# A change to a kernel

A Trainium2 kernel in raw Bass. Each change is traced through the code before it is run; then its result is given, and at the end why.

## The inputs

From the reference program:

~~~python
D_MODEL = 1024
BATCH = 1
SEQ = 512
DEPTH = 2
HEAD_DIM = 64
N_HEADS_A = 8
N_HEADS_B = 8
WIDTH_A = N_HEADS_A * HEAD_DIM
WIDTH_B = N_HEADS_B * HEAD_DIM
DILATED_CONFIGS = ((128, 1), (512, 4), (2048, 16))
SEG = 128
Q_BLOCK = 128
RET_HEADS = 4
RET_QK_DIM = D_MODEL // RET_HEADS
RET_V_DIM = 2 * D_MODEL // RET_HEADS
RET_CHUNK = 128
MLP_HIDDEN = 4 * D_MODEL
RMS_EPS = 1e-6
GN_EPS = 1e-6
EVEN_IN = 3 * WIDTH_A + 3 * WIDTH_B + N_HEADS_B
ODD_IN = 6 * D_MODEL
N_EVEN = (DEPTH + 1) // 2
N_ODD = DEPTH // 2
kernel_name = "hybrid_dilated_fox_retention_trunk"
_drawn_inputs = setup_inputs
def setup_inputs(seed: int = 0) -> dict:
    key = jax.random.key(seed)
    ks = jax.random.split(key, 12)
    f32 = jnp.float32
    out_scale = (2.0 * DEPTH) ** -0.5
    def dense(k, shape, fan_in, scale=1.0):
        return jax.random.normal(k, shape, f32) * (scale * fan_in ** -0.5)
    return {
        "x": jax.random.normal(ks[0], (BATCH, SEQ, D_MODEL), f32),
        "norm_mix_g": 1.0 + 0.02 * jax.random.normal(ks[1], (DEPTH, D_MODEL), f32),
        "norm_ffn_g": 1.0 + 0.02 * jax.random.normal(ks[2], (DEPTH, D_MODEL), f32),
        "even_w_in": dense(ks[3], (N_EVEN, D_MODEL, EVEN_IN), D_MODEL),
        "even_b_f": 2.0 + 0.5 * jax.random.normal(ks[4], (N_EVEN, N_HEADS_B), f32),
        "even_w_out": dense(ks[5], (N_EVEN, WIDTH_A + WIDTH_B, D_MODEL), WIDTH_A + WIDTH_B, out_scale),
        "odd_w_in": dense(ks[6], (N_ODD, D_MODEL, ODD_IN), D_MODEL),
        "odd_w_out": dense(ks[7], (N_ODD, 2 * D_MODEL, D_MODEL), 2 * D_MODEL, out_scale),
        "ffn_w_in": dense(ks[8], (DEPTH, D_MODEL, MLP_HIDDEN), D_MODEL),
        "ffn_w_out": dense(ks[9], (DEPTH, MLP_HIDDEN, D_MODEL), MLP_HIDDEN, out_scale),
        "final_g": 1.0 + 0.02 * jax.random.normal(ks[10], (D_MODEL,), f32),
    }
def setup_inputs(seed=0):
    import zlib
    import numpy as np
    out = dict(_drawn_inputs(seed))
    spreads = {}
    factors = {'norm_mix_g': 3.677, 'norm_ffn_g': 3.289, 'final_g': 2.927}
    for name, (base, spread) in spreads.items():
        noise = np.random.default_rng([zlib.crc32(name.encode()), seed]).standard_normal(out[name].shape)
        drawn = base * np.exp(spread * noise) if base else spread * noise
        out[name] = jnp.asarray(drawn.astype(out[name].dtype))
    for name, factor in factors.items():
        out[name] = (out[name] * factor).astype(out[name].dtype)
    return out
~~~

## The kernel

This version passes the check below. Parts that the changes do not touch are left out, as marked.

~~~python
from contextlib import ExitStack
import numpy as np
import concourse.bass as bass
from concourse import mybir
F32 = mybir.dt.float32
F32R = mybir.dt.float32r
BF16 = mybir.dt.bfloat16
ALU = mybir.AluOpType
ACT = mybir.ActivationFunctionType
P = 128
S = 512
D = 1024
TT = S // P
KT = D // P
HD = 64
WA = 512
NHEAD = 16
NFOX = 8
RH = 4
HID = 4096
CHUNKS = HID // D
EPS = 1e-6
PASSES = ((0, 0), (0, 1), (1, 0))
NEG = -1e30
BIG = 3.0e38
PAN_M0 = 8
PAN_O = PAN_M0 + 4 * CHUNKS
PAN_M1 = PAN_O + 4 * RH
JOB_M0 = 4 * PAN_M0 + 1
JOB_O = JOB_M0 + 16 * CHUNKS
JOB_M1 = JOB_O + 20 * RH
AEV_M0 = 24
AEV_O = AEV_M0 + 8 * CHUNKS
AEV_M1 = AEV_O + 12 * RH
LEV_O = 16
DEV_M0 = 9
DEV_O = DEV_M0 + 8 * CHUNKS
DEV_M1 = DEV_O + 8 * RH
DEV_END = DEV_M1 + 8 * CHUNKS
E_PANELS = [("v", 0), ("qk", 0), ("qk", 1), ("qk", 2), ("v", 1), ("qk", 3), ("out", 0), ("out", 1)]
GATE_JOB = 4
GATE_COLS = 32 + NFOX
def first_bank(jobs, q):
    return 2 + q if q < 2 else (jobs + q) % 2
def e_bank(j):
    return j if j < 4 else j % 2
def e_first_job(n):
    return 4 * n + (1 if n >= 1 else 0)
def e_job_of(pair, which):
    panel = {0: 1, 1: 2, 2: 3, 3: 5}[pair // 2]
    return e_first_job(panel) + 2 * (pair % 2) + which
def e_lev(job):
    return e_aev(job) - (4 if job < e_first_job(4) else 8)
def e_aev(job):
    return job + 1 if job < GATE_JOB else job
STEPS = {7: [(0, None, None, None)],
# ... lines 57 to 72 left out
TAIL = [(None, 15, 14, 6), (None, None, 15, None), (None, None, None, 7)]
EARLY_KT = 6
WARM_UP = 15
PT_BY_SCALAR = (False, False, True)
UNITS = ((3,), (2,), (1, 0))
ORDER = (3, 2, 1, 0)
OFF = {3: 0, 2: 512, 1: 896, 0: 1152}
def pt_count(h, u):
    mine = [v for v in range(3) if PT_BY_SCALAR[v] == PT_BY_SCALAR[u]]
    return PT_BY_SCALAR[u], len(mine) * h + mine.index(u) + 1
def out_bank(j):
    return {27: 2, 28: 3}.get(j, j % 2)
def out_order(at, q):
    return (q % 2, q // 2) if isinstance(at, int) else (q // 4, q % 4)
def trunk(nc, x_in, norm_mix_g, norm_ffn_g, even_w_in, even_b_f, even_w_out, odd_w_in, odd_w_out,
# ... lines 88 to 96 left out
    with ExitStack() as ctx:
        def sb(name, shape, dt=F32):
            return ctx.enter_context(nc.sbuf_tensor(name, shape, dt))
        def sem(name):
            return ctx.enter_context(nc.semaphore(name))
        slots = [[sb(f"w_{part}{s}", [P, 8, 512], F32R) for part in ("hi", "lo")] for s in range(2)]
        raw = sb("raw", [P, 4, 2, 512])
        x_at = nc.sbuf_base
        x = sb("x", [P, TT, D])
        hT = [sb(f"hT_{part}", [P, KT, S], F32R) for part in ("hi", "lo")]
        gain = sb("gain", [P, D])
# ... lines 108 to 110 left out
        arena_r = sb("arena_r", [P, 16, S], F32R)
        x_q = nc.alloc_sbuf_tensor_at("x_q", [P, TT * D], F32R, offset=x_at)
        arena_q = nc.alloc_sbuf_tensor_at("arena_q", [P, 10752], F32R, offset=arena_at)
        arena_f = nc.alloc_sbuf_tensor_at("arena_f", [P, KT * NFOX], F32, offset=arena_r_at)
        ident = sb("ident", [P, P])
        ident_bf = sb("ident_bf", [P, P], BF16)
        causal_bf = sb("causal_bf", [P, P], BF16)
        bias_f = sb("bias_f", [NFOX, 1])
        negmax = sb("negmax", [P, 2, 4])
        den = sb("den", [P, 2, 8])
        rden = sb("rden", [P, 8])
        ssum = sb("ssum", [P, 4])
        var = sb("var", [P, 4])
        rstd = sb("rstd", [P, 4])
        half_neg = sb("half_neg", [P, 1])
        gn_stats = sb("gn_stats", [P, 4, 6])
        gn_mv = sb("gn_mv", [P, 4, 2])
        gn_var = sb("gn_var", [P, 4])
        gn_rstd = sb("gn_rstd", [P, 4])
        wf = arena_f[:, :].rearrange("p (k n) -> p k n", k=KT)
        wf_stack = arena_q[:, 4096 - GATE_COLS * KT:4096].rearrange("p (k n) -> p k n", k=KT)
        v_sb = x[:, 0:2, :].rearrange("p a (b n) -> p (a b) n", b=2)
        q_stack = arena_q[:, 0:2048].rearrange("p (s h n) -> p s h n", s=2, h=2)
        k_stack = arena_q[:, 2048:4096].rearrange("p (s h n) -> p s h n", s=2, h=2)
        k_lo = x_q[:, 2 * D:3 * D].rearrange("p (s n) -> p s n", s=2)
        ROWS = (slice(0, HD), slice(HD, P))
        prob = arena[:, 4096:6656].rearrange("p (s n) -> p s n", s=2)
        probT = arena[:, 6656:7936]
        table = arena[:, 7936:8960].rearrange("p (s n) -> p s n", s=2)
        delta = arena[:, 8960:9472]
        lncount = arena[:, 9472:9984]
        o_sb = arena[:, 9984:10496]
        gate = arena[0:NFOX, 4096:6144].rearrange("p (s n) -> p s n", s=4)
        negc = o_sb[0:NFOX, :]
        causal = table[:, 0, 0:P]
        zeros = arena[:, 10496:10752].bitcast(BF16)
        xn = arena[:, 4096:6144].rearrange("p (s n) -> p s n", s=2)
        junk = arena[:, 6656:7680]
        relu_sb = arena[:, 0:1024].rearrange("p (s n) -> p s n", s=2)
        sq_sb = arena[:, 1024:2048].rearrange("p (s n) -> p s n", s=2)
        rq_parts = arena_q[:, 0:4096].rearrange("p (a w k n) -> p a w k n", a=2, w=2, k=2)
        att_parts = arena_q[:, 4096:6656].rearrange("p (a n) -> p a n", a=2)
        att_tmp = gain[:, :].rearrange("p (s n) -> p s n", s=2)
        y_sb = arena[:, 6656:8704].rearrange("p (t n) -> p t n", t=TT)
        decay = arena[:, 8704:10752].rearrange("p (h n) -> p h n", h=RH)
        rv_parts = [arena_r[:, 8:12, :], arena_r[:, 12:16, :]]
        ATT_OFF = (0, 512, 896, 1152)
        oT = [arena_r[:, 0:8, :], arena_r[:, 8:16, :]]
        hid = oT
        yT = [arena_r[:, 0:4, :], arena_r[:, 4:8, :]]
        bank = [ctx.enter_context(nc.psum_tensor(f"bank{i}", [P, 512], F32)) for i in range(8)]
        raw_landed = [sem(f"raw_landed{c}") for c in range(4)]
        hi_split = sem("hi_split")
        lo_split = sem("lo_split")
        job_done = sem("job_done")
        aev = sem("aev")
        lev = sem("lev")
        dev = sem("dev")
        x_landed = [sem(f"x_landed{t}") for t in range(TT)]
        ident_landed = sem("ident_landed")
        const_landed = sem("const_landed")
        wf_landed = sem("wf_landed")
        gain_landed = sem("gain_landed")
        decay_landed = sem("decay_landed")
        consts_made = sem("consts_made")
        half_made = sem("half_made")
        half_square = sem("half_square")
        sum_joined = sem("sum_joined")
        zeros_made = sem("zeros_made")
        wf_hi = sem("wf_hi")
        wf_lo = sem("wf_lo")
        ss_ready = sem("ss_ready")
        var_ready = sem("var_ready")
        rstd_ready = sem("rstd_ready")
        xn_ready = sem("xn_ready")
        xnT_done = sem("xnT_done")
        hT_hi = sem("hT_hi")
        hT_lo = sem("hT_lo")
        gate_low = sem("gate_low")
        gate_abs = sem("gate_abs")
        gate_min = sem("gate_min")
        gate_exp = sem("gate_exp")
        gate_ln = sem("gate_ln")
        negc_ready = sem("negc_ready")
        negc_saved = sem("negc_saved")
        table_tmp = sem("table_tmp")
        table_ready = sem("table_ready")
        bias_landed = [sem(f"bias_landed{i}") for i in range(2)]
        score_done = sem("score_done")
        logit_ready = sem("logit_ready")
        prob_ready = sem("prob_ready")
# ... lines 202 to 230 left out
        def _(sp):
            def load_x(t):
                sp.dma_start(x[:, t, :], x_tiles[t]).then_inc(x_landed[t], 16)
            def quarter(n, c, srcs):
                if not (isinstance(n, int) and n == 0):
                    sp.wait_ge(lo_split, 4 * n + c - 3)
                for e, src in enumerate(srcs):
                    dst = raw[:, c, e, :]
                    if len(src.shape) == 3:
                        dst = dst.rearrange("p (w n) -> p w n", w=2)
                    sp.dma_start(dst, src).then_inc(raw_landed[c], 16)
            def plain(w, r0, c0):
                return [w[bass.ds(r0 + P * k, P), bass.ds(c0, 512)] for k in range(KT)]
            def query_key(w, c0, width):
                return [w[P * k:P * k + P, bass.ds(c0, 2 * width)].rearrange("p (w n) -> p w n", w=2)[:, :, 0:256]
                        for k in range(KT)]
            def panel(n, srcs):
                for c in range(4):
                    quarter(n, c, srcs[2 * c:2 * c + 2])
            def e_panel(n):
                kind, i = E_PANELS[n]
                if kind == "v":
                    return plain(w_even, 0, 3 * WA * i + 2 * WA)
                if kind == "qk":
                    return query_key(w_even, 3 * WA * (i // 2) + 256 * (i % 2), WA)
                return plain(w_eout, 0, 512 * i)
            load_x(0)
            sp.dma_start(ident[:, :], c_ident).then_inc(ident_landed, 16)
            first = e_panel(0)
            quarter(0, 0, first[0:2])
            quarter(0, 1, first[2:4])
            load_x(1)
            for c in range(2, 4):
                quarter(0, c, first[2 * c:2 * c + 2])
            load_x(2)
            load_x(3)
            with nc.allow_non_contiguous_dma(reason="eight biases, one a partition"):
                for dst, src in ((causal, c_causal), (delta, c_delta), (lncount, c_lncount),
                                 (bias_f[:, :], even_b_f.rearrange("a f -> f a"))):
                    sp.dma_start(dst, src).then_inc(const_landed, 16)
            sp.dma_start(wf[:, :, :], w_even[:, 6 * WA:6 * WA + NFOX].rearrange("(k p) n -> p k n", p=P)
                         ).then_inc(wf_landed, 16)
            for n in range(1, PAN_M0):
                panel(n, e_panel(n))
            sp.wait_ge(pv_done, NHEAD)
            for t in range(3):
                load_x(t)
            def mlp(layer, base, c):
                w1, w2 = ffn_w_in[layer], ffn_w_out[layer]
                for e in range(2):
                    panel(base + 4 * c + e, plain(w1, 0, 1024 * c + 512 * e))
                for e in range(2):
                    panel(base + 4 * c + 2 + e, plain(w2, 1024 * c, 512 * e))
            with sp.Fori(0, CHUNKS) as c:
                mlp(0, PAN_M0, c)
            def head_qk(h):
                v = w_odd[:, 0:2 * D].rearrange("r (w n) -> r w n", w=2)
                return [v[P * k:P * k + P, :, bass.ds(256 * h, 256)] for k in range(KT)]
            def head_out(h):
                return [w_oout[bass.ds(512 * h + P * c, P), 512 * f:512 * f + 512] for c in range(4) for f in range(2)]
            panel(PAN_O, head_qk(0))
            panel(PAN_O + 1, plain(w_odd, 0, 2 * D))
            panel(PAN_O + 2, plain(w_odd, 0, 4 * D))
            with sp.Fori(1, RH) as h:
                panel(PAN_O - 1 + 4 * h, head_qk(h))
                panel(PAN_O + 4 * h, plain(w_odd, 0, 2 * D + 512 * h))
                panel(PAN_O + 1 + 4 * h, plain(w_odd, 0, 4 * D + 512 * h))
                panel(PAN_O + 2 + 4 * h, head_out(h - 1))
            panel(PAN_O + 15, head_out(RH - 1))
            with sp.Fori(0, CHUNKS) as c:
                mlp(1, PAN_M1, c)
            for t in range(TT - 1):
                sp.wait_ge(xn_ready, 16 + t + 1)
                sp.dma_start(out_tiles[t], xn[:, t % 2, :]).then_inc(out_saved[t % 2], 16)
            for f in range(2):
                half = slice(512 * f, 512 * f + 512)
                sp.wait_ge(xn_ready, 16 + TT + f)
                sp.dma_start(out_tiles[TT - 1][:, half], xn[:, 1, half]).then_inc(out_saved[1], 16)
            sp.wait_ge(out_saved[0], 16 * 2)
            sp.wait_ge(out_saved[1], 16 * 3)
        @block.tensor
        def _(pe):
            def job(parity, stat, mov, slot_waits, kts=KT, first=None):
                for k in range(kts):
                    slot_waits(k)
                    for n, (a, b) in enumerate(PASSES):
                        mm = pe.matmul(bank[parity][:, :] if first is None else bank[parity][0:first, :],
                                       stat(k, a), mov(k, b),
                                       start=(k == 0 and n == 0), stop=(k == kts - 1 and n == 2))
                mm.then_inc(job_done, 1)
            def nowait(k):
                pass
            def quarter_wait(n):
                def w(k):
                    if k % 2 == 0:
                        pe.wait_ge(lo_split, 4 * n + k // 2 + 1)
                return w
            def turn_xn(norm, t):
                pe.wait_ge(xn_ready, 4 * norm + t + 1)
                for b in range(2):
                    if t >= 2:
                        pe.wait_ge(hT_lo, 8 * norm + 2 * (t - 2) + b + 1)
                    dst = bank[4 + 2 * (t % 2) + b]
                    for k in range(4):
                        mm = pe.transpose(dst[:, P * k:P * k + P],
                                          xn[:, t % 2, P * (4 * b + k):P * (4 * b + k) + P], ident[:, :])
                    mm.then_inc(xnT_done, 1)
            def first_panel(norm, n, slot):
                w = slots[slot]
                jobs, devs = {1: (JOB_M0, DEV_M0), 2: (JOB_O, DEV_O), 3: (JOB_M1, DEV_M1)}[norm]
                turn_xn(norm, 2)
                for half in range(2):
                    pe.wait_ge(hT_lo, 8 * norm + 4 * half + 4)
                    for q in range(4):
                        if half == 0 and q == 2:
                            turn_xn(norm, 3)
                            pe.wait_ge(dev, devs)
                        dst = bank[first_bank(jobs, q)]
                        c = 256 * half
                        for k in range(KT):
                            if half == 0 and q == 0 and k % 2 == 0:
                                pe.wait_ge(lo_split, 4 * n + k // 2 + 1)
                            for i, (a, b) in enumerate(PASSES):
                                mm = pe.matmul(dst[:, c:c + 256], w[a][:, k, P * q:P * q + P],
                                               hT[b][:, k, c:c + 256],
                                               start=(k == 0 and i == 0), stop=(k == KT - 1 and i == 2))
                        if half == 1:
                            mm.then_inc(job_done, 1)
            def keep_busy(count):
                for _ in range(count):
                    pe.matmul(bank[3][:, :], zeros[:, 0:P], zeros, start=True, stop=True)
            pe.wait_ge(zeros_made, 1)
            keep_busy(WARM_UP)
            pe.wait_ge(ident_landed, 16)
            def scores_unit(h, u):
                q = 3 * h + u
                ready = ((4 * h - 1), 4 * h, 4 * h + 1)[u]
                if ready > 0:
                    pe.wait_ge(logit_ready, ready)
                if u == 0:
                    pe.wait_ge(lev, e_lev(e_job_of(h // 2, 1)))
                dst = bank[2 + q % 2]
                col = 0
                own, head, st = ROWS[h % 2], h % 2, (h // 2) % 2
                fox = h >= 8
                if h == 8 and u == 0:
                    pe.wait_ge(consts_made, 2)
                for tb in UNITS[u]:
                    n = P * (tb + 1)
                    tokens = slice(P * tb, P * tb + P)
                    pe.matmul(dst[:, col:col + n], q_stack[:, st, head, tokens], k_stack[:, st, head, 0:n],
                              start=True, stop=False)
                    mm = pe.matmul(dst[:, col:col + n], q_stack[own, st, head, tokens], k_lo[own, st, 0:n],
                                   start=False, stop=not fox)
                    if fox:
                        mm = pe.matmul(dst[:, col + n - P:col + n], ident_bf[:, :], causal_bf[:, :],
                                       start=False, stop=True)
                    col += n
                mm.then_inc(score_done, 1)
            def pt_wait(h, u):
                by_scalar, count = pt_count(h, u)
                pe.wait_ge(pt_s if by_scalar else pt_v, count)
            def turn_prob(h, u):
                q = 3 * h + u
                pe.wait_ge(prob_ready, 4 * h + (1, 2, 4)[u])
                if q >= 2:
                    pt_wait((q - 2) // 3, (q - 2) % 3)
                dst = bank[4 + q % 2]
                col = 0
                for tb in UNITS[u]:
                    for s in range(tb + 1):
                        mm = pe.transpose(dst[:, col:col + P], prob[:, h % 2, OFF[tb] + P * s:OFF[tb] + P * s + P],
                                          ident[:, :])
                        col += P
                mm.then_inc(ptT_done, 1)
            def gather_values(h):
                if h % 2 == 0 and h >= 2:
                    pe.wait_ge(o_norm, h // 2)
                pe.wait_ge(aev, e_aev(e_first_job(0 if h < 8 else 4) + 3))
                for u in range(3):
                    pt_wait(h, u)
                    for tb in UNITS[u]:
                        for s in range(tb + 1):
                            c = P * tb + HD * (h % 2)
                            o = OFF[tb] + P * s
                            mm = pe.matmul(bank[6][:, c:c + HD], probT[:, o:o + P],
                                           v_sb[:, s, HD * (h % 8):HD * (h % 8) + HD],
                                           start=(s == 0), stop=(s == tb))
                mm.then_inc(pv_done, 1)
            def turn_output(pair):
                pe.wait_ge(o_norm, pair + 1)
                if pair:
                    pe.wait_ge(oT_lo, pair)
                for t in range(TT):
                    mm = pe.transpose(bank[7][:, P * t:P * t + P], o_sb[:, P * t:P * t + P], ident[:, :])
                mm.then_inc(oT_done, 1)
            def out_part(j, ks):
                n = 6 + (j - e_first_job(6)) // 4
# ... lines 429 to 437 left out
                if ks[-1] == KT - 1:
                    mm.then_inc(job_done, 1)
            def e_job_free(j):
                if j < 2:
                    return
                p = {29: 25, 30: 26}.get(j, j - 2)
                if p == GATE_JOB:
                    pe.wait_ge(dev, 1)
                elif p < 4 or 17 <= p < 21:
                    pe.wait_ge(aev, e_aev(p))
                elif p < 25:
                    pe.wait_ge(lev, e_lev(p))
                else:
                    pe.wait_ge(dev, 1 + p - 24)
            def value_part(q, c):
                pe.wait_ge(lo_split, c + 1)
                pe.wait_ge(hT_lo, 2 * q + 1 + c // 2)
                w = slots[0]
                for k in (2 * c, 2 * c + 1):
                    for i, (a, b) in enumerate(PASSES):
                        mm = pe.matmul(bank[e_bank(q)][:, :], hT[a][:, k, P * q:P * q + P], w[b][:, k, :],
                                       start=(k == 0 and i == 0), stop=(k == KT - 1 and i == 2))
                if c == 3:
                    mm.then_inc(job_done, 1)
            turn_xn(0, 0)
            keep_busy(WARM_UP // 2)
# ... lines 464 to 473 left out
            def project(j, k, stat, mov):
                if k == 0:
                    e_job_free(j)
                for i, (a, b) in enumerate(PASSES):
                    mm = pe.matmul(bank[e_bank(j)][:, :], stat(k, a), mov(k, b), start=(k == 0 and i == 0),
                                   stop=(k == KT - 1 and i == 2))
                if k == KT - 1:
                    mm.then_inc(job_done, 1)
            pe.wait_ge(wf_lo, 1)
            e_job_free(GATE_JOB)
            for k in range(KT):
                mm = pe.matmul(bank[GATE_JOB % 2][0:GATE_COLS, :], wf_stack[:, k, :], hT[0][:, k, :],
                               start=(k == 0), stop=(k == KT - 1))
                if k < KT - 1:
                    for kk in (k, KT - 1) if k == 0 else (k,):
                        pe.matmul(bank[GATE_JOB % 2][0:NFOX, :], wf_stack[:, kk, 0:NFOX], hT[1][:, kk, :],
                                  start=False, stop=False)
            mm.then_inc(job_done, 1)
            def k_tile(j, k):
                n = (j - 1) // 4
# ... lines 494 to 508 left out
            def attention(h, g, v, pair, n):
                u, what = n // 3, n % 3
                if n == 9:
                    if pair is not None:
                        turn_output(pair)
                elif what == 0 and h is not None:
                    scores_unit(h, u)
                elif what == 1 and u == 0 and v is not None:
                    gather_values(v)
                elif what == 2 and g is not None:
                    turn_prob(g, u)
            def beside(steps, jobs_k):
                pieces = 10 * len(steps)
                for i, (j, k) in enumerate(jobs_k):
                    k_tile(j, k)
                    for n in range(i * pieces // len(jobs_k), (i + 1) * pieces // len(jobs_k)):
                        attention(*steps[n // 10], n % 10)
# ... lines 526 to 537 left out
            for j in range(29, 33):
                e_job_free(j)
                out_part(j, range(KT))
                if j in (30, 31):
                    turn_xn(1, j - 30)
            def mlp(c, pan, jobs, avs, dvs, first=None, last=None):
                if first is not None:
                    first_panel(first, pan, 0)
                for j in range(0 if first is None else 4, 8):
                    w = slots[j // 4]
                    if j < 2:
                        pe.wait_ge(dev, dvs + 8 * c - 1 + j)
                    else:
                        pe.wait_ge(aev, avs + 8 * c + j - 1)
                    waits = quarter_wait(pan + 4 * c + j // 4) if j % 4 == 0 else nowait
                    col = P * (j % 4)
                    job((jobs + j) % 2, lambda k, a: w[a][:, k, col:col + P], lambda k, b: hT[b][:, k, :], waits)
                for q in range(8):
                    w = slots[q // 4]
                    if q < 2:
                        pe.wait_ge(aev, avs + 8 * c + 7 + q)
                    else:
                        pe.wait_ge(dev, dvs + 8 * c + q - 1)
                    waits = quarter_wait(pan + 4 * c + 2 + q // 4) if q % 4 == 0 else nowait
                    def both(k, waits=waits, q=q):
                        waits(k)
                        if q == 0:
                            pe.wait_ge(hid_lo, (avs_hid[jobs]) + 8 * c + k + 1)
                    t = q % 4
                    job((jobs + q) % 2, lambda k, a: hid[a][:, k, P * t:P * t + P], lambda k, b: w[b][:, k, :], both)
                    if last is not None and q in (5, 6):
                        turn_xn(last, q - 5)
# ... lines 570 to 594 left out
            def r_qk(h, n, s):
                w = slots[s]
                for q in range(4):
                    r_free(h, "qk", q)
                    job((JOB_O + q) % 2, lambda k, a: w[a][:, k, P * q:P * q + P], lambda k, b: hT[b][:, k, :],
                        quarter_wait(n) if q == 0 else nowait)
            def r_vg(h, n, s, stage):
                w = slots[s]
                for q in range(4):
                    r_free(h, stage, q)
                    job((JOB_O + q) % 2, lambda k, a: hT[a][:, k, P * q:P * q + P], lambda k, b: w[b][:, k, :],
                        quarter_wait(n) if q == 0 else nowait)
            def r_scores(h):
                for s in range(4):
# ... lines 609 to 613 left out
                    for k in range(2):
                        for i, (a, b) in enumerate(PASSES):
                            mm = pe.matmul(bank[2 + s % 2][:, 0:n], rq_parts[:, a, 1, k, P * s:P * s + P],
                                           rq_parts[:, b, 0, k, S - n:S],
                                           start=(k == 0 and i == 0), stop=(k == 1 and i == 2))
                    mm.then_inc(rs_done, 1)
            def r_values(h):
                pe.wait_ge(lev, LEV_O + 8 * h + 8)
                for t in range(4):
                    pe.wait_ge(att_ready, 4 * h + t + 1)
                    if not (isinstance(h, int) and h == 0):
                        pe.wait_ge(yT_lo, 4 * h - 3 + t)
                    for s in range(t + 1):
                        o = ATT_OFF[s] + P * (t - s)
                        for i, (a, b) in enumerate(PASSES):
                            mm = pe.matmul(bank[4 + t][:, :], att_parts[:, a, o:o + P], rv_parts[b][:, s, :],
                                           start=(s == 0 and i == 0), stop=(s == t and i == 2))
                    mm.then_inc(ro_done, 1)
            def r_turn(h):
                for k in range(4):
                    for t in range(4):
                        if k == 0:
                            pe.wait_ge(y_ready, 4 * h + t + 1)
                        mm = pe.transpose(bank[4 + k][:, P * t:P * t + P], y_sb[:, t, P * k:P * k + P], ident[:, :])
                    mm.then_inc(yT_done, 1)
            def r_out(h, n, s, at):
                w = [slots[s][b][:, :, :].rearrange("p (k f) n -> p k (f n)", f=2) for b in range(2)]
# ... lines 641 to 643 left out
                    def waits(k, q=q):
                        if q == 0:
                            pe.wait_ge(lo_split, 4 * n + k + 1)
                            pe.wait_ge(yT_lo, 4 * h + k + 1)
# ... lines 648 to 670 left out
        def _(act):
            def split(n, c, slot, first_job=None):
                if first_job is not None:
                    act.wait_ge(job_done, first_job)
                act.wait_ge(raw_landed[c], 32 * n + 32)
                nc.scalar.activation(slots[slot][0][:, 2 * c:2 * c + 2, :], raw[:, c], ACT.Copy).then_inc(hi_split, 1)
# ... lines 677 to 689 left out
            def hT_parts(norm, t):
                for b in range(2):
                    act.wait_ge(xnT_done, 8 * norm + 2 * t + b + 1)
                    nc.scalar.activation(hT[0][:, 4 * b:4 * b + 4, P * t:P * t + P],
                                         bank[4 + 2 * (t % 2) + b][:, :].rearrange("p (k n) -> p k n", k=4),
                                         ACT.Copy).then_inc(hT_hi, 1)
# ... lines 696 to 725 left out
            def exps(h, tbs):
                for tb in tbs:
                    c = ORDER.index(tb)
                    act.wait_ge(logit_ready, 4 * h + c + 1)
                    n = P * (tb + 1)
                    v = prob[:, h % 2, OFF[tb]:OFF[tb] + n]
                    pair, k = h // 2, 2 * tb + h % 2
                    nc.scalar.activation(v, v, ACT.Exp, bias=negmax[:, h % 2, c:c + 1], scale=-1.0,
                                         accum_out=den[:, pair % 2, k:k + 1]).then_inc(prob_ready, 1)
            def output_hi(pair):
                act.wait_ge(oT_done, pair + 1)
                nc.scalar.activation(oT[0][:, pair, :], bank[7][:, :], ACT.Copy).then_inc(oT_hi, 1)
            def copy_turned(g, u):
                act.wait_ge(ptT_done, 3 * g + u + 1)
                o, n = OFF[UNITS[u][0]], (512, 384, 384)[u]
                nc.scalar.activation(probT[:, o:o + n], bank[4 + (3 * g + u) % 2][:, 0:n],
                                     ACT.Copy).then_inc(pt_s, 1)
            def step(h, g, v, pair):
                for u in range(3):
                    if h is not None:
                        exps(h, UNITS[u])
                    if g is not None and PT_BY_SCALAR[u]:
                        copy_turned(g, u)
                if pair is not None:
                    output_hi(pair)
            for n, (kind, i) in enumerate(E_PANELS):
                for q in range(4):
# ... lines 753 to 762 left out
                    if kind == "qk":
# ... lines 764 to 768 left out
                        for head, own in enumerate(ROWS):
# ... lines 770 to 772 left out
                            else:
                                for rows in ROWS:
                                    last = nc.scalar.activation(k_stack[rows, st, head, :], src[own, :], ACT.Copy)
                        last.then_inc(aev, 1)
                    for st in STEPS.get(j, []):
                        step(*st)
# ... lines 779 to 786 left out
                if n == 5:
                    for st in TAIL:
                        step(*st)
            def mlp(c, pan, jobs, hids, last=False, first=False):
                for j in range(8):
                    parity = first_bank(jobs, j) if first else (jobs + j) % 2
                    n = 4 * c + j // 4
                    split(pan + n + 1, j % 4, (j // 4 + 1) % 2, jobs + 16 * c + j if j % 4 == 0 else None)
                    act.wait_ge(job_done, jobs + 16 * c + j + 1)
                    nc.scalar.activation(relu_sb[:, j % 2, :], bank[parity][:, :], ACT.Relu).then_inc(aev, 1)
                    act.wait_ge(sq_ready, hids + 8 * c + j + 1)
                    nc.scalar.activation(hid[0][:, j, :], sq_sb[:, j % 2, :], ACT.Copy).then_inc(hid_hi, 1)
                for q in range(8):
                    if not (last and q >= 4):
                        n = 4 * c + 2 + q // 4
                        split(pan + n + 1, q % 4, (q // 4 + 1) % 2, jobs + 16 * c + 8 + q if q % 4 == 0 else None)
# ... lines 803 to 807 left out
            def r_evac(h, n, s, stage, jobs):
                for q in range(4):
                    split(n + 1, q, 1 - s, jobs if q == 0 else None)
                    act.wait_ge(job_done, jobs + q + 1)
                    src = bank[first_bank(JOB_O, q) if isinstance(h, int) and stage == "qk" else (JOB_O + q) % 2][:, :]
                    if stage == "qk":
                        dst = rq_parts[:, 0, q // 2, q % 2, :]
                    else:
                        dst = (rv_parts[0] if stage == "v" else y_sb)[:, q, :]
                    nc.scalar.activation(dst, src, ACT.Silu if stage == "g" else ACT.Copy).then_inc(aev, 1)
            def r_att_hi(h):
                for s in range(4):
                    o, n = ATT_OFF[s], S - P * s
                    act.wait_ge(att_prod, 4 * h + s + 1)
                    nc.scalar.activation(att_parts[:, 0, o:o + n], att_tmp[:, s % 2, 0:n], ACT.Copy).then_inc(att_hi, 1)
            def r_scale(h):
                for t in range(4):
                    act.wait_ge(gn_r, 4 * h + t + 1)
                    act.wait_ge(y_part, 4 * h + t + 1)
                    nc.scalar.activation(y_sb[:, t, :], y_sb[:, t, :], ACT.Copy,
                                         scale=gn_rstd[:, t:t + 1]).then_inc(y_ready, 1)
            def r_turn(h):
                for k in range(4):
                    act.wait_ge(yT_done, 4 * h + k + 1)
                    nc.scalar.activation(yT[0][:, k, :], bank[4 + k][:, :], ACT.Copy).then_inc(yT_hi, 1)
            def r_out_split(n, s, jobs):
                for c in range(4):
                    split(n + 1, c, 1 - s, jobs if c == 0 else None)
# ... lines 836 to 858 left out
        def _(dve):
            def split(n, c, slot):
                dve.wait_ge(hi_split, 4 * n + c + 1)
                nc.vector.tensor_tensor(slots[slot][1][:, 2 * c:2 * c + 2, :], raw[:, c],
                                        slots[slot][0][:, 2 * c:2 * c + 2, :].bitcast(F32),
                                        ALU.subtract).then_inc(lo_split, 1)
            def variance(norm, t):
                dve.wait_ge(ss_ready, 4 * norm + t + 1)
                if norm == 4 and t == TT - 1:
                    nc.vector.tensor_tensor(ssum[:, t:t + 1], ssum[:, t:t + 1], ssum[:, 0:1],
                                            ALU.add).then_inc(sum_joined, 1)
                    dve.wait_ge(sum_joined, 1)
                nc.vector.tensor_scalar(var[:, t:t + 1], ssum[:, t:t + 1], 1.0 / D, EPS, ALU.mult,
                                        ALU.add).then_inc(var_ready, 1)
# ... lines 873 to 885 left out
            def hT_parts(norm, t):
                for b in range(2):
                    dve.wait_ge(hT_hi, 8 * norm + 2 * t + b + 1)
                    hi = hT[0][:, 4 * b:4 * b + 4, P * t:P * t + P].bitcast(F32)
                    nc.vector.tensor_tensor(hT[1][:, 4 * b:4 * b + 4, P * t:P * t + P],
                                            bank[4 + 2 * (t % 2) + b][:, :].rearrange("p (k n) -> p k n", k=4),
                                            hi, ALU.subtract).then_inc(hT_lo, 1)
            def residual(parity, f, t, jobs_done):
                dve.wait_ge(job_done, jobs_done)
                v = x[:, t, 512 * f:512 * f + 512]
                nc.vector.tensor_tensor(v, bank[parity][:, :], v, ALU.add).then_inc(dev, 1)
            def norm_of(t):
                variance(0, t)
                normed(0, t)
# ... lines 900 to 918 left out
            def logits(h, u):
# ... lines 920 to 930 left out
                for tb in UNITS[u]:
# ... lines 932 to 934 left out
                    nc.vector.tensor_tensor_reduce(
                        out=prob[:, h % 2, OFF[tb]:OFF[tb] + n], in0=bank[2 + (3 * h + u) % 2][:, col:col + n],
                        in1=tab, scale=-1.0, scalar=BIG, op0=ALU.add, op1=ALU.min,
                        accum_out=negmax[:, h % 2, c:c + 1]).then_inc(logit_ready, 1)
                    col += n
            def copy_turned(g, u):
                dve.wait_ge(ptT_done, 3 * g + u + 1)
                o, n = OFF[UNITS[u][0]], (512, 384, 384)[u]
                nc.vector.tensor_copy(probT[:, o:o + n], bank[4 + (3 * g + u) % 2][:, 0:n]).then_inc(pt_v, 1)
# ... lines 944 to 957 left out
            def output_lo(pair):
                dve.wait_ge(oT_hi, pair + 1)
                nc.vector.tensor_tensor(oT[1][:, pair, :], bank[7][:, :], oT[0][:, pair, :].bitcast(F32),
                                        ALU.subtract).then_inc(oT_lo, 1)
            def step(h, g, v, pair):
                for u in range(3):
                    if h is not None:
                        logits(h, u)
                    if g is not None and not PT_BY_SCALAR[u]:
                        copy_turned(g, u)
                if v is not None and v % 2 == 1:
                    normalise(v // 2)
                if pair is not None:
                    output_lo(pair)
            for n, (kind, i) in enumerate(E_PANELS):
                for q in range(4):
                    j = e_first_job(n) + q
                    if kind != "out":
                        split(n + 1, q, (n + 1) % 2)
                    if kind == "qk":
                        pair, which = 2 * i + q // 2, q % 2
                        dve.wait_ge(aev, e_aev(j))
                        st, src = pair % 2, bank[j % 2]
                        for head, own in enumerate(ROWS):
                            if which == 0:
                                last = nc.vector.scalar_tensor_tensor(
                                    out=q_stack[ROWS[1 - head], st, head, :], in0=src[own, :], scalar=HD ** -0.5,
                                    in1=q_stack[own, st, head, :].bitcast(F32), op0=ALU.mult, op1=ALU.subtract)
                            else:
                                last = nc.vector.tensor_tensor(k_lo[own, st, :], src[own, :],
                                                               k_stack[own, st, head, :].bitcast(F32), ALU.subtract)
                        last.then_inc(lev, 1)
                    if kind == "out":
                        if i == 0 and q < 3:
                            dve.wait_ge(x_landed[q], 32)
                        residual(out_bank(j), i, q, j + 1)
                        split(n + 1, q, (n + 1) % 2)
                    if kind == "out" and i == 1:
                        variance(1, q)
                        normed(1, q)
                        if q >= 1:
                            hT_parts(1, q - 1)
                    for st in STEPS.get(j, []):
                        step(*st)
                if n == 5:
                    for st in TAIL:
                        step(*st)
                if n == 0:
                    dve.wait_ge(gate_low, 1)
                    nc.vector.scalar_tensor_tensor(out=gate[:, 0, :], in0=bank[GATE_JOB % 2][0:NFOX, :],
                                                   scalar=bias_f[:, 0:1], in1=gate[:, 2, :], op0=ALU.add,
                                                   op1=ALU.add).then_inc(dev, 1)
                    dve.wait_ge(dev, 1)
                    nc.vector.scalar_tensor_tensor(out=gate[:, 1, :], in0=gate[:, 0, :], scalar=-1.0, in1=gate[:, 0, :],
                                                   op0=ALU.mult, op1=ALU.max).then_inc(gate_abs, 1)
# ... lines 1013 to 1015 left out
                    nc.vector.tensor_tensor_scan(negc, gate[:, 1, :], gate[:, 3, :], 0.0, ALU.add,
                                                 ALU.subtract).then_inc(negc_ready, 1)
            hT_parts(1, TT - 1)
            def mlp(c, pan, jobs, avs, hids, norm=None):
                for j in range(8):
                    split(pan + 4 * c + j // 4 + 1, j % 4, (j // 4 + 1) % 2)
                    dve.wait_ge(hid_lo, hids + 8 * c + j - 1) if (hids or j >= 2 or not isinstance(c, int)) else None
                    dve.wait_ge(aev, avs + 8 * c + j + 1)
                    nc.vector.tensor_tensor(sq_sb[:, j % 2, :], relu_sb[:, j % 2, :], relu_sb[:, j % 2, :],
                                            ALU.mult).then_inc(sq_ready, 1)
                    dve.wait_ge(hid_hi, hids + 8 * c + j + 1)
                    nc.vector.tensor_tensor(hid[1][:, j, :], sq_sb[:, j % 2, :], hid[0][:, j, :].bitcast(F32),
                                            ALU.subtract).then_inc(hid_lo, 1)
                for q in range(8):
                    if not (norm == 4 and q >= 4):
                        split(pan + 4 * c + 3 + q // 4, q % 4, (q // 4 + 1) % 2)
                    residual((jobs + q) % 2, q // 4, q % 4, jobs + 16 * c + 8 + q + 1)
                    if norm is not None and q >= 4:
                        t = q % 4
                        variance(norm, t)
                        normed(norm, t)
                        if t >= 1 and norm < 4:
                            hT_parts(norm, t - 1)
                if norm is not None and norm < 4:
                    hT_parts(norm, TT - 1)
# ... lines 1041 to 1044 left out
            def r_split(n, s):
                for c in range(4):
                    split(n + 1, c, 1 - s)
            def r_lo(h, n, s, stage):
                for q in range(4):
                    split(n + 1, q, 1 - s)
                    src = bank[first_bank(JOB_O, q) if isinstance(h, int) and stage == "qk" else (JOB_O + q) % 2]
                    if stage == "qk":
                        hi, lo = (rq_parts[:, a, q // 2, q % 2, :] for a in range(2))
                    else:
                        hi, lo = (rv_parts[a][:, q, :] for a in range(2))
                    dve.wait_ge(aev, AEV_O + 12 * h + (0 if stage == "qk" else 4) + q + 1)
                    nc.vector.tensor_tensor(lo, src[:, :], hi.bitcast(F32), ALU.subtract).then_inc(lev, 1)
            def r_decay(h, table_row):
                def product(s):
                    n = S - P * s
                    if s == 0 and isinstance(h, int):
                        dve.wait_ge(xn_ready, 12)
                    if s >= 2:
                        dve.wait_ge(att_ready, 4 * h + s - 1)
                    dve.wait_ge(rs_done, 4 * h + s + 1)
                    nc.vector.tensor_tensor(att_tmp[:, s % 2, 0:n], bank[2 + s % 2][:, 0:n],
                                            table_row(n), ALU.mult).then_inc(att_prod, 1)
                def low(s):
                    o, n = ATT_OFF[s], S - P * s
                    dve.wait_ge(att_hi, 4 * h + s + 1)
                    nc.vector.tensor_tensor(att_parts[:, 1, o:o + n], att_tmp[:, s % 2, 0:n],
                                            att_parts[:, 0, o:o + n].bitcast(F32), ALU.subtract).then_inc(att_ready, 1)
# ... lines 1073 to 1078 left out
                def stats(t):
                    nc.vector.bn_stats(gn_stats[:, t, :], bank[4 + t][:, :]).then_inc(gn_st, 1)
                def aggregate(t):
                    nc.vector.bn_aggr(gn_mv[:, t, :], gn_stats[:, t, :]).then_inc(gn_ag, 1)
# ... lines 1083 to 1103 left out
            def r_turn(h):
                for k in range(4):
                    dve.wait_ge(yT_hi, 4 * h + k + 1)
                    nc.vector.tensor_tensor(yT[1][:, k, :], bank[4 + k][:, :], yT[0][:, k, :].bitcast(F32),
                                            ALU.subtract).then_inc(yT_lo, 1)
            def r_out(n, s, jobs, norm=None):
# ... lines 1110 to 1119 left out
                if norm is not None:
                    hT_parts(norm, TT - 1)
            dve.wait_ge(decay_landed, 16)
            r_lo(0, PAN_O, 0, "qk")
# ... lines 1124 to 1137 left out
            r_out(PAN_O + 15, 1, JOB_O + 72, norm=3)
            with dve.Fori(0, CHUNKS - 1) as c:
                mlp(c, PAN_M1, JOB_M1, AEV_M1, 32)
            mlp(CHUNKS - 1, PAN_M1, JOB_M1, AEV_M1, 32, norm=4)
        @block.gpsimd
        def _(pool):
            nc.gpsimd.memset(arena[:, 10496:10752], 0.0).then_inc(zeros_made, 1)
            nc.gpsimd.memset(half_neg[:, :], -0.5).then_inc(half_made, 1)
            def load_gain(norm):
                if norm:
                    pool.wait_ge(xn_ready, 4 * norm)
                pool.dma_start(gain[:, :], gains[norm].to_broadcast([P, D])).then_inc(gain_landed, 16)
            def inv_std(norm):
                for t in range(TT):
                    pool.wait_ge(var_ready, 4 * norm + t + 1)
                    nc.gpsimd.tensor_tensor(rstd[:, t:t + 1], var[:, t:t + 1], half_neg[:, :],
                                            ALU.pow).then_inc(rstd_ready, 1)
            load_gain(0)
            pool.wait_ge(half_made, 1)
            inv_std(0)
            load_gain(1)
            for h in range(8):
                if h == 0:
                    pool.wait_ge(consts_made, 2)
                if h >= 2:
                    pool.wait_ge(logit_ready, 4 * (h - 1))
                nc.gpsimd.tensor_scalar(table[:, h % 2, :], delta, -(2.0 ** -(h + 1)), None,
                                        ALU.mult).then_inc(table_tmp, 1)
                pool.wait_ge(table_tmp, h + 1)
                nc.gpsimd.tensor_tensor(table[:, h % 2, :], table[:, h % 2, :], lncount,
                                        ALU.add).then_inc(table_ready, 1)
                if h == 1:
                    pool.wait_ge(negc_ready, 1)
                    pool.dma_start(negc_dram, negc).then_inc(negc_saved, 16)
            pool.wait_ge(negc_saved, 16)
            for h in range(8, 16):
                pool.wait_ge(logit_ready, 4 * (h - 1))
                pool.dma_start(table[:, h % 2, :], negc_dram[h - 8:h - 7, :].to_broadcast([P, S])
                               ).then_inc(bias_landed[h % 2], 16)
            inv_std(1)
            load_gain(2)
            pool.dma_start(decay, c_decay).then_inc(decay_landed, 16)
            inv_std(2)
            def gn_inv_std(h):
                for t in range(4):
                    pool.wait_ge(gn_v, 4 * h + t + 1)
                    nc.gpsimd.tensor_tensor(gn_rstd[:, t:t + 1], gn_var[:, t:t + 1], half_neg[:, :],
                                            ALU.pow).then_inc(gn_r, 1)
            with pool.Fori(0, RH) as h:
                gn_inv_std(h)
            pool.wait_ge(att_ready, 4 * RH)
            load_gain(3)
            inv_std(3)
            load_gain(4)
            inv_std(4)
_INS = ["x", "norm_mix_g", "norm_ffn_g", "even_w_in", "even_b_f", "even_w_out", "odd_w_in", "odd_w_out",
# ... lines 1194 to 1208 left out
def kernel(**inputs):
# ... lines 1210 to 1213 left out
    for name, a in [(n, inputs[n]) for n in _INS] + list(constants().items()):
        a = np.ascontiguousarray(a)
        arrays[f"in_{name}"] = a
        args.append(nc.dram_tensor(f"in_{name}", a.shape, mybir.dt.from_np(a.dtype), kind="ExternalInput").ap())
    args.append(nc.dram_tensor("out_0", (1, S, D), F32, kind="ExternalOutput").ap())
    negc_dram = nc.dram_tensor("negc_dram", (NFOX, S), F32, kind="Internal").ap()
# ... lines 1220 to 1223 left out
~~~

## The check

Each version is built for the chip and then run in the instruction-level simulator with its race detector on. The run must end, and the outputs must be finite and agree with the reference within bounds. A version can fail by a data race, a semaphore race, a deadlock, NaN or inf, wrong values, a read of memory that it has not written, or a refusal by the build. The simulator fills memory that was never written with NaN and refuses most reads of bytes that still belong to an earlier tile. The race detector takes semaphore waits and drains, with what follows from them, as order. Queue order serves between TensorE's matmuls and transposes, except in the row-tile case below; on another engine it does not order a compute instruction's write after an earlier compute instruction's read, whatever the distance. It also counts as data races, when nothing orders them, two engines on one PSUM bank and 32-partition quadrant, reads included; two matmuls from different row tiles of one tiling mode into one bank and quadrant; and two Pool instructions in which different Q7 cores both read or both write the same 16 partitions, the cores being counted from each operand's start partition. A wait on an engine's compute instruction covers its earlier compute instructions. Most reads of SBUF or PSUM bytes last written under another tensor's name are refused, padding included.

## Change 1, to the kernel above

~~~diff
--- before.py
+++ after.py
@@ -132,7 +132,7 @@
         v_sb = x[:, 0:2, :].rearrange("p a (b n) -> p (a b) n", b=2)
         q_stack = arena_q[:, 0:2048].rearrange("p (s h n) -> p s h n", s=2, h=2)
         k_stack = arena_q[:, 2048:4096].rearrange("p (s h n) -> p s h n", s=2, h=2)
-        k_lo = x_q[:, 2 * D:3 * D].rearrange("p (s n) -> p s n", s=2)
+        k_lo = x_q[:, 2 * D:4 * D].rearrange("p (s h n) -> p s h n", s=2, h=2)
         ROWS = (slice(0, HD), slice(HD, P))
         prob = arena[:, 4096:6656].rearrange("p (s n) -> p s n", s=2)
         probT = arena[:, 6656:7936]
@@ -177,6 +177,7 @@
         half_square = sem("half_square")
         sum_joined = sem("sum_joined")
         zeros_made = sem("zeros_made")
+        k_zeros = sem("k_zeros")
         wf_hi = sem("wf_hi")
         wf_lo = sem("wf_lo")
         ss_ready = sem("ss_ready")
@@ -273,7 +274,7 @@
             for n in range(1, PAN_M0):
                 panel(n, e_panel(n))
             sp.wait_ge(pv_done, NHEAD)
-            for t in range(3):
+            for t in range(TT):
                 load_x(t)
             def mlp(layer, base, c):
                 w1, w2 = ffn_w_in[layer], ffn_w_out[layer]
@@ -371,8 +372,10 @@
                     pe.wait_ge(lev, e_lev(e_job_of(h // 2, 1)))
                 dst = bank[2 + q % 2]
                 col = 0
-                own, head, st = ROWS[h % 2], h % 2, (h // 2) % 2
+                head, st = h % 2, (h // 2) % 2
                 fox = h >= 8
+                if h == 0 and u == 0:
+                    pe.wait_ge(k_zeros, 2)
                 if h == 8 and u == 0:
                     pe.wait_ge(consts_made, 2)
                 for tb in UNITS[u]:
@@ -380,7 +383,7 @@
                     tokens = slice(P * tb, P * tb + P)
                     pe.matmul(dst[:, col:col + n], q_stack[:, st, head, tokens], k_stack[:, st, head, 0:n],
                               start=True, stop=False)
-                    mm = pe.matmul(dst[:, col:col + n], q_stack[own, st, head, tokens], k_lo[own, st, 0:n],
+                    mm = pe.matmul(dst[:, col:col + n], q_stack[:, st, head, tokens], k_lo[:, st, head, 0:n],
                                    start=False, stop=not fox)
                     if fox:
                         mm = pe.matmul(dst[:, col + n - P:col + n], ident_bf[:, :], causal_bf[:, :],
@@ -984,11 +987,11 @@
                                     out=q_stack[ROWS[1 - head], st, head, :], in0=src[own, :], scalar=HD ** -0.5,
                                     in1=q_stack[own, st, head, :].bitcast(F32), op0=ALU.mult, op1=ALU.subtract)
                             else:
-                                last = nc.vector.tensor_tensor(k_lo[own, st, :], src[own, :],
+                                last = nc.vector.tensor_tensor(k_lo[own, st, head, :], src[own, :],
                                                                k_stack[own, st, head, :].bitcast(F32), ALU.subtract)
                         last.then_inc(lev, 1)
                     if kind == "out":
-                        if i == 0 and q < 3:
+                        if i == 0:
                             dve.wait_ge(x_landed[q], 32)
                         residual(out_bank(j), i, q, j + 1)
                         split(n + 1, q, (n + 1) % 2)
@@ -1156,6 +1159,8 @@
             pool.wait_ge(half_made, 1)
             inv_std(0)
             load_gain(1)
+            for head, own in enumerate(ROWS):
+                nc.gpsimd.memset(k_lo[ROWS[1 - head], :, head, :].bitcast(F32), 0.0).then_inc(k_zeros, 1)
             for h in range(8):
                 if h == 0:
                     pool.wait_ge(consts_made, 2)
~~~

### Trace

1. The hunks, in order.
- `k_lo` grows from `x_q[:, 2*D:3*D]` as (s, n) to `x_q[:, 2*D:4*D]` as (s, h, n). It now covers the bytes of `x[:, 2, :]` and `x[:, 3, :]`.
- New semaphore `k_zeros`.
- SP reloads four x tiles after `pv_done`, so `x_landed[3]` gets a second increment.
- `scores_unit` drops `own` and waits `k_zeros >= 2` at h = 0, u = 0.
- The second score matmul contracts over 128 partitions: `q_stack[:, st, head, tokens]` with `k_lo[:, st, head, 0:n]`, into banks 2 and 3.
- VectorE writes `k_lo[own, st, head, :]`.
- VectorE waits `x_landed[q] >= 32` for q = 0..3.
- Pool gains two memsets into `k_lo`, after `load_gain(1)`, each adding 1 to `k_zeros`.

2. Layout. `x_q` is `[P, 4096]` at `offset=x_at`, the start of `x`. Columns 2048:4096 are 2048 elements, so n = 512. The slices are (s0,h0) 2048:2560, (s0,h1) 2560:3072, (s1,h0) 3072:3584 and (s1,h1) 3584:4096. Stage 0 lies on x tile 2 and stage 1 on x tile 3. Everything stays inside `x_q` and nothing is allocated. `v_sb` occupies x tiles 0 and 1 and is clear of it.

3. Values. Head 0 has own = 0:64. `q_stack[0:64, st, 0]` holds the high part, and VectorE writes the low part into `q_stack[ROWS[1 - head], st, head]`, partitions 64:128. The new matmul gives q_hi·k_lo on 0:64 plus q_lo·0 on 64:128. That equals the old product, provided the zeros are in place and q_lo is finite. The first matmul already reads those same 128 partitions of `q_stack`. The memset for head 0 clears partitions 64:128 of (s0,h0) and (s1,h0). The memset for head 1 clears partitions 0:64 of (s0,h1) and (s1,h1). VectorE writes only the complementary `own` partitions, so the zeros last through all 16 heads.

4. Legality of the new operands. The memsets write SBUF from Pool, starting at partition 64 or 0, 64 partitions, as F32 through `.bitcast(F32)`, with a free pattern of 2 × 512 at step 1024. Pool may write SBUF. The matmul operands are both F32R, start at partition 0 and have n ≤ 512. Whether the build objects to an F32R matmul reading bytes written through an F32 view, the Trainium skill does not say. The name is `x_q` for the memset, the VectorE write and the TensorE read, so the naming rule is met.

5. Do the memsets land on x tiles 2 and 3 while norm 0 still reads them? Pool's sequence is `inv_std(0)`, then `load_gain(1)`, then the memsets. `load_gain(1)` begins with `pool.wait_ge(xn_ready, 4 * norm)`, which is `xn_ready >= 4`. `turn_xn` waits `xn_ready >= 4 * norm + t + 1`, so count 4 marks the normalised tile 3 of norm 0. `normed` and `square_sum` are left out. The printed chain is: `variance` waits `ss_ready` (which covers ScalarE's read), `inv_std` waits `var_ready`, and `xn_ready` reaches 4 on the last normalised tile. A wait on an engine's compute instruction covers its earlier compute instructions, so the reads of tiles 2 and 3, and the first loads before them, precede the memsets. This suspicion closes on that wait.

6. Neighbours of the memsets on Pool. The stream now reads:
- `dma_start(gain...)` from `load_gain(1)`;
- memset A, head 0: `k_lo[64:128, :, 0, :]`, `.then_inc(k_zeros, 1)`;
- memset B, head 1: `k_lo[0:64, :, 1, :]`, `.then_inc(k_zeros, 1)`;
- `pool.wait_ge(consts_made, 2)`, then `tensor_scalar(table[:, 0, :], delta, ...)` on partitions 0:128.

No wait stands between A and B. Their partitions are disjoint: A writes 64:128 and B writes 0:64. They share no group of 16 partitions, so this pair is clear.

7. Do different Q7 cores write the same 16 partitions in two unordered Pool instructions? The check counts cores from each operand's start partition. A starts at partition 64, so its cores are: core 0 on 64:80, core 1 on 80:96, core 2 on 96:112, core 3 on 112:128. The `tensor_scalar` into `table[:, 0, :]` starts at partition 0, so 64:80 is written by core 4, 80:96 by core 5, and so on. Both instructions write partitions 64:80, A through core 0 and the table write through core 4. The rule as stated goes by partitions, not by bytes, so it does not matter that the tensors differ. B starts at 0 and maps cores 0 to 3 as the table write does.

8. Is there an order between A and the table write? The only wait between them is `consts_made >= 2`. Its increments are in left-out lines. The only printed wait on `k_zeros` is TensorE's, at `scores_unit(0, 0)`. That point comes after panel 0, the gate job and the first query/key jobs. For `consts_made` to follow A, its producer would have to sit behind that TensorE wait. The score of head 0 feeds `logits`, which adds `tab`, and Pool raises `table_ready` only after passing `consts_made`. Nothing printed places `consts_made` downstream of `k_zeros`. Pool never waits on `k_zeros` itself. The Trainium skill, "GPSIMD Engine Reference", states that consecutive Pool instructions are no barrier between the cores: each core starts the next instruction once its own share is done. The pair A and `tensor_scalar(table[:, 0, :])` is therefore unordered on every schedule.

9. Looking backwards from A. The last `inv_std(0)` instruction writes `rstd[:, 3:4]` on 128 partitions. It increments `rstd_ready`, which `normed` needs before `xn_ready` reaches 4, and Pool waits for that count. That side appears ordered.

10. `k_zeros`. There are two increments of 1 and one wait for 2. Only both together meet it. Pool reaches the memsets on `xn_ready >= 4`, which needs nothing from the scores, so there is no cycle.

11. Reload of x. `sp.wait_ge(pv_done, NHEAD)` follows the last `gather_values` on TensorE and covers every score matmul that reads `k_lo`. Those matmuls follow the memsets by `k_zeros` and VectorE's writes by `lev`. `load_x(3)` raises `x_landed[3]` from 16 to 32. For i = 0, q = 0..3 (jobs 25 to 28), VectorE waits for 32 before `residual` reads `x[:, q, 0:512]`. The i = 1 residuals come later on the same engine, behind those waits. Tile 3 is rewritten whole under the name `x` before it is read.

12. VectorE's first write into tile 3 bytes is pair 1, st = 1. It comes after norm 0 in its own stream, behind `aev` waits that follow jobs built on all of hT. It is ordered.

13. Weighing. Layout, values, the reload of x and the count on `k_zeros` hold. One fault remains: memset A, starting at partition 64, and the following 128-partition table write put different Q7 cores on partitions 64:128 with no wait ordering them. It is structural and arises early, before the first score. A refusal by the build over the F32 view of an F32R operand is not shown by the printed lines. The forecast is a data race reported on the Pool pair.

Verdict before the run: it fails with a data race (chance of passing: 22 in 100).

### Result

The version failed with a data race.

~~~text
RaceCondition: Serialization hazard (Pool instruction with Q7 core 0 writing SBUF partitions 64-79 then Pool instruction with Q7 core 4 writing SBUF partitions 64-79): the earlier instruction is Pool instruction #14 and engine Pool is only synchronized with Pool instructions through #12 when the current instruction issues; two Q7 cores both reading, or both writing, the same 16 SBUF partitions at the same time can corrupt data and hang the Pool engine (seen on trn2 hardware). Make the Pool engine wait for the earlier instruction's completion before it issues the current one.
Earlier instruction:
I-9414 :  PL Memset out=[dt.float32@x_q_49_set+264192:[[4096, 64], [1024, 2], [1, 512]]] mode=Const constant=0  update:S[k_zeros]++1
Current instruction:
I-9417 :  PL TensorScalarPtr wait:S[consts_made]>=2 out=[dt.float32@arena_set+7936:[[10752, 128], [1, 512]]] in=[dt.float32@arena_set+8960:[[10752, 128], [1, 512]], -0.5] op0=AluOpType.mult reverse0=False op1=AluOpType.bypass reverse1=False apply_transpose=False is_tensor_scalar_addr=False is_scalar_tensor_tensor=False is_tensor_tensor_scan=False negate_second_output=False  update:S[table_tmp]++1
~~~

## Trying a fix

Steps 7 and 8 found this fault. I-9414, Pool #14, is the head 0 memset from partition 64: core 0 on 64-79. I-9417 writes `table` from partition 0: core 4 there. Pool is synchronized through #12 only. The repair needs a Pool wait for `k_zeros` at 2 before the table loop.

~~~diff
--- before.py
+++ after.py
@@ -1162,4 +1162,5 @@
             for head, own in enumerate(ROWS):
                 nc.gpsimd.memset(k_lo[ROWS[1 - head], :, head, :].bitcast(F32), 0.0).then_inc(k_zeros, 1)
+            pool.wait_ge(k_zeros, 2)
             for h in range(8):
                 if h == 0:
~~~

Both memsets complete before Pool issues any `table` instruction, so cores 0 and 4 no longer meet on partitions 64-79, nor any pair above them. The two increments precede the wait on Pool, so 2 is always reached and no cycle forms. The memsets need no wait between them, their partitions being disjoint. What remains is a fault the race hid, such as left-out readers of `x`; this seems unlikely. Chance of passing: 88 in 100.

The patched version passed the check.

The run confirms that Pool's wait removes the reported race and that no other fault shows in the simulator; the patched version was not run on a chip. The patch cures the fault by real ordering and keeps the whole change. A count of 2 also holds the first table write behind memset B, which uses the same cores as that write, so that overlap is given up. No other printed place needs mending.

## Why change 1 failed

The rule comes from the check and the message: two Pool instructions in which different Q7 cores both read or both write the same 16 partitions need a wait or an explicit drain that covers the earlier one's completion, whatever the bytes. Here both write. Before the change every printed Pool compute instruction started at partition 0, so each core kept its own partitions.

The message reports possible corruption and hangs seen on trn2. The Trainium skill, "GPSIMD Engine Reference", agrees that consecutive Pool instructions are no barrier between cores. This kernel was not run on a chip.

The trace in hindsight. Steps 7 and 8 decided it, naming the cores, the partitions and the pair reported.

Step 6 holds: A writes 64:128 and B writes 0:64, so the two share no group of 16 partitions. The patched version puts no wait between them and passed.

Step 8 rested on left-out increments of `consts_made`; the message confirms that they do not cover memset A. Steps 5 and 9 rested on the left-out `normed` and `square_sum`; the patched version bears them out in the simulator. It also settles step 4: the build accepts the F32 view of `k_lo`. The trace named no second fault, and the run showed none.

To carry over. When a change makes Pool compute instructions start their operands at different partitions, map cores to partitions from each operand's start. Where different cores both read or both write the same 16 partitions in two of them, look for an order that makes Pool wait for the earlier one's completion before it issues the later one. A wait by another engine, such as TensorE's on `k_zeros`, does not order Pool against itself unless Pool then waits for something that follows that wait.
